# A change to a kernel

A Trainium2 kernel in Tile. Each change is traced through the code before it is run; then its result is given, and at the end why.

## The inputs

From the reference program:

~~~python
D_MODEL = 1024
BATCH = 1
SEQ = 2048
DEPTH = 2
CTX_LEN = 256
GRID_W = 64
MLA_HEADS = 4
QK_NOPE = 64
QK_ROPE = 32
V_DIM = 64
Q_LORA = 256
KV_LORA = 128
ATTN_W = MLA_HEADS * V_DIM
Q_BLOCK = 128
ROPE_BASE = 10000.0
AXIS_DIM = QK_ROPE // 2
AXIS_FREQS = AXIS_DIM // 2
CONV_W = 256
CONV_K = 31
FOURIER_W = 256
FOURIER_GROUPS = 4
FOURIER_GDIM = FOURIER_W // FOURIER_GROUPS
SGU_W = 256
SGU_GROUPS = 4
SGU_GDIM = SGU_W // SGU_GROUPS
CHUNK = 128
MIX_W = ATTN_W + CONV_W + FOURIER_W + SGU_W
Q_OFF = 0
KV_OFF = Q_OFF + Q_LORA
ROPE_OFF = KV_OFF + KV_LORA
CONV_OFF = ROPE_OFF + QK_ROPE
FOUR_OFF = CONV_OFF + 2 * CONV_W
SGU_OFF = FOUR_OFF + FOURIER_W
GATE_OFF = SGU_OFF + 2 * SGU_W
IN_DIM = GATE_OFF + MIX_W
RMS_EPS = 1e-6
LN_EPS = 1e-5
kernel_name = "hymba_style_mla_conformer_fnet_gmlp_dit"
_drawn_inputs = setup_inputs
def setup_inputs(seed: int = 0) -> dict:
    key = jax.random.key(seed)
    ks = iter(jax.random.split(key, 40))
    f32 = jnp.float32
    def nrm(shape, s):
        return jax.random.normal(next(ks), shape, f32) * s
    def gain(shape):
        return 1.0 + 0.02 * jax.random.normal(next(ks), shape, f32)
    L = DEPTH
    return {
        "x": nrm((BATCH, SEQ, D_MODEL), 1.0),
        "c": nrm((BATCH, D_MODEL), 1.0),
        "ctx": nrm((BATCH, CTX_LEN, D_MODEL), 1.0),
        "c_ctx": nrm((D_MODEL,), 1.0),
        "w_ada": nrm((L, D_MODEL, 3 * D_MODEL), 0.5 * D_MODEL ** -0.5),
        "b_ada": nrm((L, 3 * D_MODEL), 0.01),
        "norm_g": gain((L, D_MODEL)),
        "w_in": nrm((L, D_MODEL, IN_DIM), D_MODEL ** -0.5),
        "q_norm_g": gain((L, Q_LORA)),
        "w_uq": nrm((L, Q_LORA, MLA_HEADS * (QK_NOPE + QK_ROPE)), Q_LORA ** -0.5),
        "kv_norm_g": gain((L, KV_LORA)),
        "w_ukv": nrm((L, KV_LORA, MLA_HEADS * (QK_NOPE + V_DIM)), KV_LORA ** -0.5),
        "conv_w": nrm((L, CONV_K, CONV_W), CONV_K ** -0.5),
        "conv_b": nrm((L, CONV_W), 0.01),
        "conv_ln_g": gain((L, CONV_W)),
        "conv_ln_b": nrm((L, CONV_W), 0.01),
        "w_pw": nrm((L, CONV_W, CONV_W), CONV_W ** -0.5),
        "b_pw": nrm((L, CONV_W), 0.01),
        "w_fourier": nrm((L, FOURIER_W, FOURIER_W), FOURIER_W ** -0.5),
        "b_fourier": nrm((L, FOURIER_W), 0.01),
        "sgu_ln_g": gain((L, SGU_W)),
        "sgu_ln_b": nrm((L, SGU_W), 0.01),
        "w_s": nrm((L, SGU_GROUPS, CHUNK, CHUNK), 0.5 * CHUNK ** -0.5),
        "b_s": 1.0 + nrm((L, SGU_GROUPS, CHUNK), 0.1),
        "w_out": nrm((L, MIX_W, D_MODEL), MIX_W ** -0.5),
        "final_g": gain((D_MODEL,)),
    }
def setup_inputs(seed=0):
    import zlib
    import numpy as np
    out = dict(_drawn_inputs(seed))
    spreads = {}
    factors = {'ctx': 8.0,
     'c_ctx': 8.0,
     'b_ada': 6.647,
     'norm_g': 8.0,
     'q_norm_g': 8.0,
     'w_uq': 5.06,
     'kv_norm_g': 8.0,
     'conv_b': 64.0,
     'conv_ln_g': 60.936,
     'conv_ln_b': 200.0,
     'b_pw': 183.869,
     'b_fourier': 180.696,
     'sgu_ln_g': 8.0,
     'sgu_ln_b': 22.878,
     'b_s': 3.809,
     'final_g': 23.555}
    for name, (base, spread) in spreads.items():
        noise = np.random.default_rng([zlib.crc32(name.encode()), seed]).standard_normal(out[name].shape)
        drawn = base * np.exp(spread * noise) if base else spread * noise
        out[name] = __import__('jax').numpy.asarray(drawn.astype(out[name].dtype))
    for name, factor in factors.items():
        out[name] = (out[name] * factor).astype(out[name].dtype)
    return out
~~~

## The kernel

This version passes the check below. Parts that the changes do not touch are left out, as marked.

~~~python
import math
from contextlib import ExitStack
import numpy as np
import concourse.bass as bass
import concourse.tile as tile
from concourse import mybir
from concourse.masks import make_identity
F32 = mybir.dt.float32
F32R = mybir.dt.float32r
AF = mybir.ActivationFunctionType
ALU = mybir.AluOpType
AX = mybir.AxisListType
PSUM = bass.MemoryType.PSUM
DRAM = bass.MemoryType.DRAM
P = 128
L = 2
D = 1024
KT = D // P
T = 2048
C = 256
NTOK = T + C
SBS = [[(0, 384, 0), (384, 384, 384)], [(768, 384, 0), (1152, 384, 384)],
       [(1536, 256, 0), (1792, 256, 256), (T, C, 512)]]
SBW = 768
CBLK = [(0, 512), (512, 512), (1024, 512), (1536, 512), (T, C)]
LOW = -10 ** 7
WB, EB, EB2 = 20, 11, 6
H = 4
KC = 31
HALO = KC // 2
SCALE = 1.0 / math.sqrt(96.0)
RMS_EPS = 1e-6
LN_EPS = 1e-5
def _perm():
    r = np.arange
    rope = 384 + r(32)
    rot = 384 + (r(32) ^ 8)
    a = np.concatenate([r(256), rope, rot])
    b = np.concatenate([1440 + r(256), 256 + r(128)])
    cm = {
        "u": 1184 + r(256),
        "gs": 1696 + 768 + r(256),
        "c0": np.concatenate([416 + r(128), 672 + r(128)]),
        "c1": np.concatenate([544 + r(128), 800 + r(128)]),
        "f": 928 + r(256),
# ... lines 46 to 50 left out
CM_ORDER = ["u", "gs", "f", "c0", "c1", "ga", "gc", "gf"]
def _kmaj(w):
    l, k, n = w.shape
    return np.ascontiguousarray(w.reshape(l, k // P, P, n).transpose(0, 2, 1, 3))
def _vec(v):
    l, n = v.shape
    return np.ascontiguousarray(v.reshape(l, n // P, P).transpose(2, 0, 1))
def _tables():
# ... lines 59 to 69 left out
    cosq = np.ascontiguousarray(np.tile(cos.T, (4, 1)))
    sinq = np.ascontiguousarray(np.tile(sin.T, (4, 1)))
# ... lines 72 to 77 left out
    cd = np.ascontiguousarray(cd.transpose(1, 0, 2)).astype(f32)
    sc = 1.0 / math.sqrt(T)
    m = np.arange(512)
    j = np.arange(512)
    def tab(fn, rows, ks):
        return fn(2 * np.pi * ((rows[:, None] * ks[None]) % T) / T) * sc
    mo = np.where(m == 0, 512, m)
    ft = np.stack([
# ... lines 86 to 90 left out
    ft = np.ascontiguousarray(ft.reshape(4, 4, P, 512).transpose(0, 2, 1, 3)).astype(f32)
    alt = (np.where(j % 2 == 0, 1.0, -1.0) * sc).astype(f32)
    altr = np.ascontiguousarray(alt[None, :])
    altc = np.ascontiguousarray(alt[:P, None])
# ... lines 95 to 138 left out
class Kern:
    def __init__(self, tc, A, outT):
        self.tc = tc
        self.nc = tc.nc
        self.A = A
        self.outT = outT
        self.n = 0
        self.pse = self.np = self.ap = None
    def nm(self, s):
        self.n += 1
        return f"{s}_{self.n}"
    def t(self, pool, tag, shape, dt=F32, bufs=1):
        return pool.tile(shape, dt, tag=tag, name=self.nm(tag), bufs=bufs)
    XB = {"nx": 8, "nq": 2, "th": 8, "co": 3}
    def x(self, tag, w=384, dt=F32):
        pool = {"nx": self.np, "nq": self.np, "th": self.ap, "co": self.xp}[tag]
        return pool.tile([P, 384], dt, tag=tag, name=self.nm(tag), bufs=self.XB[tag])[:, :w]
    def st(self):
        return self.xp.tile([P, 8], F32, tag="st", name=self.nm("st"), bufs=24)
    def sq(self):
        return self.xp.tile([P, 256], F32, tag="sq", name=self.nm("sq"), bufs=5)
    def dg(self):
        return self.xp.tile([P, P], F32, tag="dg", name=self.nm("dg"), bufs=4)
    def bank(self, tag):
        return self.ps.tile([P, 512], F32, tag=tag, name=self.nm(tag), bufs=self.psb[tag])
    def psum(self, **bufs):
        if self.pse is not None:
            self.pse.close()
        self.pse = ExitStack()
        self.ps = self.pse.enter_context(self.tc.tile_pool(name=self.nm("psum"), bufs=1, space=PSUM, reuse_waits="tile"))
        self.psb = bufs
    def pool(self, name, side):
        return self.tc.tile_pool(name=name, bufs=1, reuse_waits="tile", side=side)
    def low(self):
        return self.tc.high_priority(LOW)
    def split(self, src, hi, lo):
        self.nc.scalar.copy(out=hi, in_=src)
        self.nc.vector.tensor_tensor(lo, src, hi.bitcast(F32), op=ALU.subtract)
    def mm3(self, out, ks, start=True, stop=True):
        n = len(ks)
        mm = self.nc.tensor.matmul
        for i, (lh, ll, rh, rl) in enumerate(ks):
            mm(out, lhsT=lh, rhs=rh, start=start and i == 0, stop=False)
            mm(out, lhsT=lh, rhs=rl, start=False, stop=False)
            mm(out, lhsT=ll, rhs=rh, start=False, stop=stop and i == n - 1)
    def rpow(self, out, in_):
        self.nc.gpsimd.tensor_tensor(out, in_, self.mhalf[:, :in_.shape[-1]], op=ALU.pow)
    def const(self, name, eng):
        src = self.A[name]
        tl = self.cp.tile(list(src.shape), F32, name="c_" + name)
        eng.dma_start(out=tl, in_=src)
        self.v[name] = tl
    def consts(self):
# ... lines 192 to 195 left out
        self.sil = cp.tile([P, KT, 2], F32, name="sil")
        nc.scalar.activation(out=self.sil, in_=self.v["cc"], func=AF.Silu)
        self.ident = cp.tile([P, P], F32, name="ident")
        make_identity(nc, self.ident)
        self.ones = cp.tile([P, P], F32, name="ones")
        nc.vector.memset(self.ones, 1.0)
        self.mhalf = cp.tile([P, 8], F32, name="mhalf")
        nc.vector.memset(self.mhalf, -0.5)
    def late_consts(self):
        for k in ("qg", "kvg", "sg", "sb", "cw", "cb", "clg", "clb", "bpw", "bf", "cd", "fg"):
            self.const(k, self.nc.gpsimd)
    def ada_alloc(self):
        self.adav = [self.cp.tile([P, 24, 2], F32, name=f"ada{l}") for l in range(L)]
        self.amul = [self.cp.tile([P, KT, 2], F32, name=f"amul{l}") for l in range(L)]
    def ada(self, l, pool, order, bufs, tag):
        nc = self.nc
        av, am = self.adav[l], self.amul[l]
        for m in order:
            w = self.t(pool, "wada", [P, KT, P], bufs=bufs)
            (nc.sync if m % 2 == 0 or l else nc.scalar).dma_start(out=w, in_=self.A["wada"][l, m])
            ps = self.bank(tag)
            for k in range(KT):
                nc.tensor.matmul(ps[:, :2], lhsT=w[:, k], rhs=self.sil[:, k], start=k == 0, stop=k == KT - 1)
            nc.vector.tensor_scalar(av[:, m], ps[:, :2], self.v["bada"][:, l, m:m + 1], None, op0=ALU.add)
            if 8 <= m < 16:
                k = m - 8
                nc.vector.tensor_scalar(am[:, k], av[:, m], 1.0, self.v["ng"][:, l, k:k + 1],
                                        op0=ALU.add, op1=ALU.mult)
            yield
    def rms_bcast(self, xs, w):
        nc = self.nc
        acc = None
        for k in range(KT):
            sq = self.x("nq", w)
            nc.scalar.activation(out=sq, in_=xs[k], func=AF.Square)
            if acc is not None:
                nc.vector.tensor_tensor(sq, acc, sq, op=ALU.add)
            acc = sq
        nt = w // P
        st = self.bank("pj")
        for t in range(nt):
            nc.tensor.matmul(st[:, t:t + 1], lhsT=acc[:, t * P:(t + 1) * P], rhs=self.ones[:, :1],
                             start=True, stop=True)
        ms, r = self.st(), self.st()
        nc.vector.tensor_scalar(ms[:, :nt], st[:, :nt], 1.0 / D, RMS_EPS, op0=ALU.mult, op1=ALU.add)
        self.rpow(r[:, :nt], ms[:, :nt])
        rb = self.bank("pj")
        for t in range(nt):
            dg = self.dg()
            nc.gpsimd.tensor_scalar(dg, self.ident, r[:, t:t + 1], None, op0=ALU.mult)
            nc.tensor.matmul(rb[:, t * P:(t + 1) * P], lhsT=self.ones, rhs=dg, start=True, stop=True)
        return rb[:, :w]
    def norm_sb(self, l, sb, xsrc, hp):
        nc = self.nc
        h = [tuple(self.t(hp, f"h{q}{k}", [P, SBW], F32R) for q in "hl") for k in range(KT)]
        for t0, w, c0 in sb:
            s = 1 if t0 == T else 0
            xs = []
            for k in range(KT):
                x = self.x("nx", w)
                nc.sync.dma_start(out=x, in_=xsrc(k, t0, w))
                xs.append(x)
            rb = self.rms_bcast(xs, w)
            for k in range(KT):
                y = xs[k]
                nc.vector.scalar_tensor_tensor(y, y, self.amul[l][:, k, s:s + 1], rb, op0=ALU.mult, op1=ALU.mult)
                hi, lo = (q[:, c0:c0 + w] for q in h[k])
                sh = self.adav[l][:, k, s:s + 1]
                nc.scalar.activation(out=hi, in_=y, func=AF.Identity, bias=sh)
                nc.vector.scalar_tensor_tensor(lo, y, sh, hi.bitcast(F32), op0=ALU.add, op1=ALU.subtract)
        return h
    def load_w(self, src, n, wp):
        nc = self.nc
        ws = []
        for k in range(KT):
            if k % 2 == 0:
                st = self.t(wp, "wst", [P, 2, 384], bufs=2)
                nc.sync.dma_start(out=st[:, :, :n], in_=src[:, k:k + 2, :])
            hi, lo = (self.t(wp, "w", [P, 384], F32R, WB)[:, :n] for _ in range(2))
            self.split(st[:, k % 2, :n], hi, lo)
            ws.append((hi, lo))
        return ws
    def layer_weights(self, l, lp):
        nc, A, v = self.nc, self.A, self.v
        def gsplit(src, g, tag):
            st = self.t(lp, "wst", [P, 2, 384], bufs=2).rearrange("p a b -> p (a b)")[:, :512]
            nc.gpsimd.dma_start(out=st, in_=src)
            hi, lo = (self.t(lp, tag + q, [P, 512], F32R) for q in "hl")
            nc.scalar.activation(out=hi, in_=st, func=AF.Copy, scale=g)
            nc.vector.scalar_tensor_tensor(lo, st, g, hi.bitcast(F32), op0=ALU.mult, op1=ALU.subtract)
            return hi, lo
        W = {"ukv": gsplit(A["wukv"][l], v["kvg"][:, l, 0:1], "uk")}
        qs = self.st()
        nc.vector.tensor_scalar(qs[:, 0:2], v["qg"][:, l], SCALE, None, op0=ALU.mult)
        W["uq"] = [gsplit(A["wuq"][l, :, k], qs[:, k:k + 1], f"uq{k}") for k in range(2)]
        ws = self.t(lp, "ws", [P, 4, P])
        nc.gpsimd.dma_start(out=ws, in_=A["wsT"][l])
        bs = self.t(lp, "bs", [P, 2, P])
        nc.gpsimd.dma_start(out=bs, in_=A["bs"][l])
        ps = self.bank("pj")
# ... lines 296 to 304 left out
    def put(self, src, dst):
        w = src.shape[-1]
        pr = src.shape[0]
        hi, lo = self.x("th", w, F32R)[0:pr], self.x("th", w, F32R)[0:pr]
        self.split(src, hi, lo)
        self.nc.sync.dma_start(out=dst[0], in_=hi.bitcast(F32))
        self.nc.sync.dma_start(out=dst[1], in_=lo.bitcast(F32))
    def tm_b(self, l, seg, h, w, W, S, M):
        nc, v = self.nc, self.v
        t0, bw, cl0 = seg
# ... lines 315 to 371 left out
        nc, A = self.nc, self.A
        t0, bw, cl0 = seg
# ... lines 374 to 416 left out
        def proj(m):
            ps = self.bank("pj")
            ms = slice(m * P, (m + 1) * P)
            self.mm3(ps[:, :bw], [(W["uq"][k][0][:, ms], W["uq"][k][1][:, ms], cs[k][0], cs[k][1])
                                  for k in range(2)])
            return ps[:, :bw]
        dst = (S["qrh"][:, t0:t0 + bw], S["qrl"][:, t0:t0 + bw])
        pr = proj(2)
# ... lines 425 to 438 left out
        t0, bw, c0 = seg
        def prod(m):
            ps = self.bank("mm")
            ms = slice(m * P, (m + 1) * P)
            self.mm3(ps[:, :bw], [(w[k][0][:, ms], w[k][1][:, ms], h[k][0][:, c0:c0 + bw], h[k][1][:, c0:c0 + bw])
                                  for k in range(KT)])
            return ps[:, :bw]
# ... lines 446 to 473 left out
    def phase_a(self, l, xsrc, S, hcur, h0, h1, lp, conv):
        A = self.A
        W = self.layer_weights(l, lp)
        for i, sb in enumerate(SBS):
            cmb = [g for g in sb if not (l == L - 1 and g[0] == T)]
            M = [self.t(lp, f"m{c}", [P, SBW]) for c in range(2)]
# ... lines 480 to 495 left out
    def fourier(self, l, S, p):
        nc, A, v = self.nc, self.A, self.v
        full = l < L - 1
        def T_(tag, shape, dt=F32, bufs=1):
            return self.t(p, tag, shape, dt, bufs)
        wc = []
# ... lines 502 to 559 left out
        for i in (0, 2):
# ... lines 561 to 577 left out
            for m in range(2):
# ... lines 579 to 582 left out
                if i == 0:
# ... lines 584 to 592 left out
                    e = self.st()
                    nc.vector.tensor_scalar(e[:, 0:1], ymid[:, m:m + 1], 1.0 / math.sqrt(T), bias,
                                            op0=ALU.mult, op1=ALU.add)
                    nc.vector.tensor_tensor(o[:, N2:N2 + 1], pe[:, 0:1], e[:, 0:1], op=ALU.add)
                else:
                    nc.vector.tensor_scalar(aa, psa[m], bias, None, op0=ALU.add)
                    nc.vector.tensor_tensor(o[:, 1:N2:2], aa, bb, op=ALU.add)
                    nc.vector.tensor_tensor(o[:, N - 1:N2:-2], aa, bb, op=ALU.subtract)
        for m in range(2):
            nc.sync.dma_start(out=S["four"][m * P:(m + 1) * P, 0:T], in_=outs[m])
        if not full:
            return
        fc = []
        for c in range(2):
            st = T_("fst", [P, 512], bufs=2)[:, :C]
            nc.sync.dma_start(out=st, in_=S["f"][c * P:(c + 1) * P, T:NTOK])
            hi, lo = T_("fh", [P, 512], F32R, 2)[:, :C], T_("fl", [P, 512], F32R, 2)[:, :C]
            self.split(st, hi, lo)
            fc.append((hi, lo))
        cxs, ycs = [], []
        for i in range(2):
            st = T_("fst", [P, 512], bufs=2)
            nc.sync.dma_start(out=st.rearrange("p (a b) -> p a b", b=C), in_=A["cx"][:, i])
            hi, lo = T_("fth", [P, 512], F32R, 4), T_("ftl", [P, 512], F32R, 4)
            self.split(st, hi, lo)
            cxs.append((hi, lo))
            ps = self.bank("hold")
            for t in range(2):
                sl = slice(t * P, (t + 1) * P)
                self.mm3(ps[:, t * 256:t * 256 + 256],
                         [(fc[k][0][:, sl], fc[k][1][:, sl], wc[i][0][:, k * 256:k * 256 + 256],
                           wc[i][1][:, k * 256:k * 256 + 256]) for k in range(2)])
            yh, yl = T_("yh", [P, 512], F32R, 4), T_("yl", [P, 512], F32R, 4)
            self.split(ps, yh, yl)
            ycs.append((yh, yl))
        for m in range(2):
            ps = self.bank("hold")
            ks = []
            for i in range(2):
                for t in range(2):
                    a = slice(t * 256 + m * P, t * 256 + m * P + P)
                    r = slice(t * 256, t * 256 + 256)
                    ks.append((ycs[i][0][:, a], ycs[i][1][:, a], cxs[i][0][:, r], cxs[i][1][:, r]))
            self.mm3(ps[:, :C], ks)
            o = T_("fb", [P, 512], bufs=3)[:, :C]
            nc.vector.tensor_scalar(o, ps[:, :C], bf[:, l, m:m + 1], None, op0=ALU.add)
            nc.sync.dma_start(out=S["four"][m * P:(m + 1) * P, T:NTOK], in_=o)
    def load_k(self, S, pool, pr):
        out = []
        for q in range(2):
            h = 2 * pr + q
            kk = []
            for part in "hl":
                k = self.t(pool, f"k{q}{part}", [96, NTOK], F32R)
                for c in range(0, NTOK, 1152):
                    s = slice(c, c + 1152)
                    self.nc.sync.dma_start(out=k[0:64, s].bitcast(F32), in_=S["kn" + part][64 * h:64 * h + 64, s])
                    self.nc.sync.dma_start(out=k[64:96, s].bitcast(F32), in_=S["kr" + part][:, s])
                kk.append(k)
            out.append(kk)
        return out
    def load_q(self, S, pool, h, q0):
        out = []
        for part in "hl":
            q = self.t(pool, "q" + part, [96, 256], F32R, 4)
            s = slice(q0, q0 + 256)
            self.nc.sync.dma_start(out=q[0:64].bitcast(F32), in_=S["qn" + part][64 * h:64 * h + 64, s])
            self.nc.sync.dma_start(out=q[64:96].bitcast(F32), in_=S["qr" + part][32 * h:32 * h + 32, s])
            out.append(q)
        return out
    def score_steps(self, p, job, kk, qq, q0):
        nc = self.nc
        tiles = []
        mx, nb, sm, rs = (self.st() for _ in range(4))
        qs = slice(q0, q0 + P)
        groups = [(0, 1024), (1024, 1024), (T, C)] if job.k0 == 0 else [(T, C)]
        n = len(groups)
        for i, (c0, w) in enumerate(groups):
            ps = self.ps.tile([P, 1024 if w > 512 else 512], F32, tag=f"s{w}", name=self.nm("s"),
                              bufs=2 if w > 512 else 1)
            for c in range(0, w, 512):
                v = min(512, w - c)
                a = c0 + c
                self.mm3(ps[:, c:c + v], [(qq[0][:, qs], qq[1][:, qs], kk[0][:, a:a + v], kk[1][:, a:a + v])])
                if c + v == w:
                    nc.vector.reduce_max(mx[:, i:i + 1], ps[:, :w], axis=AX.X)
                    tiles.append((ps, w))
                if i < n - 1 or c + v < w:
                    yield
        nc.vector.reduce_max(nb[:, 0:1], mx[:, :n], axis=AX.X, negate=True)
        es = []
        for i, (ps, w) in enumerate(tiles):
            e = self.t(p, f"e{w}", [P, w], bufs=EB if w > 512 else EB2)
            nc.scalar.activation(out=e, in_=ps[:, :w], func=AF.Exp, bias=nb[:, 0:1], accum_out=sm[:, i:i + 1])
            es += [e[:, k:k + P] for k in range(0, w, P)]
        nc.vector.reduce_sum(rs[:, 0:1], sm[:, :n], axis=AX.X)
        nc.vector.reciprocal(rs[:, 1:2], rs[:, 0:1])
        job.es.append((es, rs))
        yield
    def av_steps(self, p, vt, job):
        nc = self.nc
        dgs = []
        for j in range(4):
            dg = self.dg()
            nc.gpsimd.tensor_scalar(dg, self.ident, job.es[j][1][:, 1:2], None, op0=ALU.mult)
            dgs.append(dg)
        def product(kt, et):
            g = job.k0 // P + kt
            for q in range(2):
                h = 2 * job.p + q
                nc.tensor.matmul(job.o[64 * q:64 * q + 64, 0:256], lhsT=vt[:, g, 64 * h:64 * h + 64],
                                 rhs=et[:, 256 * q:256 * q + 256], start=kt == 0, stop=kt == job.nk - 1)
        pend = None
        for kt in range(job.nk):
            ps = self.bank("t")
            for j in range(4):
                nc.tensor.transpose(ps[:, j * P:(j + 1) * P], job.es[j][0][kt], self.ident)
            et = self.t(p, "et", [P, 512], bufs=3)
            if self.evac == "v":
                nc.vector.tensor_copy(et, ps)
            else:
                nc.scalar.copy(out=et, in_=ps)
            if pend is None:
                job.o = self.bank("o")
            else:
                product(*pend)
            pend = (kt, et)
            if kt == 1:
                rb = self.bank("t")
                for j in range(4):
                    q, t = j // 2, j % 2
                    nc.tensor.matmul(rb[64 * q:64 * q + 64, t * P:(t + 1) * P], lhsT=self.ones[:, :64], rhs=dgs[j],
                                     start=True, stop=True)
                rs = self.x("co", 256)
                nc.scalar.copy(out=rs, in_=rb[:, 0:256])
            if kt == job.nk - 1:
                product(*pend)
                nc.vector.tensor_tensor(rs, job.o[:, 0:256], rs, op=ALU.mult)
                nc.sync.dma_start(out=job.S["att"][job.p * P:(job.p + 1) * P, job.q0:job.q0 + 256], in_=rs)
            yield
    PLAN = ["ssvsasvv", "ssvsasavv"]
    def attention(self, l, S, p, vt, qpool, pr, keys, av, side):
        qs = list(range(0, T, 256)) + ([T] if l < L - 1 else [])
        for q0 in qs:
            job = Job()
            job.p, job.q0, job.S = pr, q0, S
            job.k0, klen = (0, NTOK) if q0 < T else (T, C)
            job.nk = klen // P
            job.es = []
            qq = [self.load_q(S, qpool, 2 * pr + q, q0) for q in range(2)]
            for j in range(4):
                sc = self.score_steps(p, job, keys[j // 2], qq[j // 2], (j % 2) * P)
                for c in self.PLAN[j % 2]:
                    if c == "s":
                        next(sc, None)
                    elif av is not None:
                        self.evac = c
                        next(av, None)
                for _ in sc:
                    pass
                side()
            if av is not None:
                for _ in av:
                    pass
            av = self.av_steps(p, vt, job)
        return av
    def load_wo(self, l, pool, ks):
        ws = []
        for k in ks:
            hi, lo = self.t(pool, f"woh{k}", [P, D], F32R), self.t(pool, f"wol{k}", [P, D], F32R)
            for c in (0, 512):
                st = self.t(pool, "wost", [P, 512], bufs=2)
                self.nc.sync.dma_start(out=st, in_=self.A["wout"][l, :, k, c:c + 512])
                self.split(st, hi[:, c:c + 512], lo[:, c:c + 512])
            ws.append((hi, lo))
        return ws
    def out_block(self, l, t0, xsrc, xdst, S, ws, p):
        nc = self.nc
        last = l == L - 1
        bw = 256
        s = 1 if t0 == T else 0
        sl = slice(t0, t0 + bw)
        ys = []
        for k in range(KT):
            br = self.t(p, "br", [P, bw], bufs=5)
            src = (S["att"], S["conv"], S["four"], S["ys"])[k // 2]
            nc.sync.dma_start(out=br, in_=src[(k % 2) * P:(k % 2) * P + P, sl])
            if k < 6:
                gt = self.t(p, "gt", [P, bw], bufs=4)
                nc.sync.dma_start(out=gt, in_=S["g"][k * P:(k + 1) * P, sl])
                nc.gpsimd.tensor_tensor(br, br, gt, op=ALU.mult)
            hi, lo = (self.t(p, "y" + q, [P, bw], F32R, 14) for q in "hl")
            self.split(br, hi, lo)
            ys.append((hi, lo))
        xn = []
        for m in range(KT):
            ms = slice(m * P, (m + 1) * P)
            x = self.t(p, "xn", [P, bw], bufs=12 if last else 5)
            nc.sync.dma_start(out=x, in_=xsrc(m, t0, bw))
            ps = self.bank("mm")[:, :bw]
            self.mm3(ps, [(ws[k][0][:, ms], ws[k][1][:, ms], ys[k][0], ys[k][1]) for k in range(KT)])
            nc.vector.scalar_tensor_tensor(x, ps, self.adav[l][:, 16 + m, s:s + 1], x, op0=ALU.mult, op1=ALU.add)
            if last:
                xn.append(x)
            else:
                nc.sync.dma_start(out=xdst(m, t0, bw), in_=x)
        if last:
            rb = self.rms_bcast(xn, bw)
            for m in range(KT):
                nc.vector.scalar_tensor_tensor(xn[m], xn[m], self.v["fg"][:, 0, m:m + 1], rb, op0=ALU.mult, op1=ALU.mult)
                nc.sync.dma_start(out=self.outT[m * P:(m + 1) * P, sl], in_=xn[m])
    def scratch(self, l):
        return {n: self.dr.tile(shape, F32, name=f"{n}{l}") for n, shape in (
            ("knh", [256, NTOK]), ("knl", [256, NTOK]), ("krh", [32, NTOK]), ("krl", [32, NTOK]),
            ("qnh", [256, NTOK]), ("qnl", [256, NTOK]), ("qrh", [P, NTOK]), ("qrl", [P, NTOK]),
            ("v", [P, NTOK // P, 256]), ("glu", [256, NTOK]), ("dw", [256, NTOK]), ("f", [256, NTOK]),
            ("ys", [256, NTOK]), ("g", [768, NTOK]), ("att", [256, NTOK]), ("conv", [256, NTOK]),
            ("four", [256, NTOK]))}
    def build(self):
        tc, nc, A = self.tc, self.nc, self.A
        with ExitStack() as es:
            self.cp = es.enter_context(self.pool("cst", "left"))
            self.dr = es.enter_context(tc.tile_pool(name="dr", bufs=1, space=DRAM))
            self.xp = es.enter_context(self.pool("work", "left"))
            cpool = es.enter_context(self.pool("conv", "left"))
            x1 = self.dr.tile([D, NTOK], F32, name="x1")
            def x0src(k, t0, w):
                r = slice(k * P, (k + 1) * P)
                return A["ctxT"][r, t0 - T:t0 - T + w] if t0 >= T else A["xT"][r, t0:t0 + w]
            def x1src(k, t0, w):
                return x1[k * P:(k + 1) * P, t0:t0 + w]
            self.psum(mm=3, hold=3, pj=2)
            self.consts()
            self.ada_alloc()
            S = self.scratch(0)
            h0 = self.pool("h0_0", "right")
            h0p = self.np = h0.__enter__()
            with self.pool("ada0", "right") as ap:
                for _ in self.ada(0, ap, [m for k in range(8) for m in (8 + k, k)], 8, "pj"):
                    pass
                self.late_consts()
                for _ in self.ada(0, ap, range(16, 24), 8, "pj"):
                    pass
            hcur = self.norm_sb(0, SBS[0], x0src, h0p)
            for l in range(L):
                xs = x0src if l == 0 else x1src
                conv = Conv(self, l, S, cpool)
                with self.pool(f"A{l}", "left") as lp, self.pool(f"h1_{l}", "right") as h1p:
                    self.ap = lp
                    self.phase_a(l, xs, S, hcur, h0p, h1p, lp, conv)
                h0.__exit__(None, None, None)
                k0 = self.pool(f"K0_{l}", "left")
                k0p = k0.__enter__()
                with self.pool(f"VQ{l}", "right") as vq:
                    vt = self.t(vq, "v", [P, NTOK // P, 256])
                    with self.pool(f"F{l}", "right") as p:
                        self.fourier(l, S, p)
                    keys = self.load_k(S, k0p, 0)
                    nc.sync.dma_start(out=vt, in_=S["v"][:, :, :])
                    self.psum(t=2, o=1)
                    with self.pool(f"B{l}", "right") as p:
                        bg = [conv.tail(p)]
                        if l + 1 < L:
                            bg.insert(0, self.ada(l + 1, p, range(24), 2, "t"))
                        def side():
                            while bg:
                                try:
                                    next(bg[0])
                                    return
                                except StopIteration:
                                    bg.pop(0)
                        av = self.attention(l, S, p, vt, vq, 0, keys, None, side)
                        k0.__exit__(None, None, None)
                        keys = self.load_k(S, p, 1)
                        wo = self.pool(f"W0_{l}", "left")
                        wop = wo.__enter__()
                        with self.low():
                            ws = self.load_wo(l, wop, range(4))
                        av = self.attention(l, S, p, vt, vq, 1, keys, av, side)
                        while bg:
                            side()
                        for i, _ in enumerate(av):
                            self.evac = "va"[i % 2]
                last = l == L - 1
                self.psum(mm=3, hold=3, pj=2)
                if not last:
                    h0 = self.pool(f"h0_{l + 1}", "right")
                    h0p = self.np = h0.__enter__()
                with self.pool(f"O{l}", "right") as p:
                    if last:
                        self.np = p
                    ws += self.load_wo(l, p, range(4, 8))
                    for t0 in list(range(0, T, 256)) + ([] if last else [T]):
                        self.out_block(l, t0, xs, x1src, S, ws, p)
                    if not last:
                        hcur = self.norm_sb(l + 1, SBS[0], x1src, h0p)
                        S = self.scratch(l + 1)
                wo.__exit__(None, None, None)
            self.pse.close()
class Job:
    pass
class Conv:
    def __init__(self, k, l, S, pool):
        self.k, self.l, self.S, self.p = k, l, S, pool
        self.blocks = CBLK if l < L - 1 else CBLK[:-1]
        self.next = 0
        self.w = None
    def avail(self, ntok):
        k = self.k
        while self.next < len(self.blocks):
            t0, w = self.blocks[self.next]
            need = t0 + w + HALO if t0 + w < T else t0 + w
            if need > ntok:
                break
            with k.low():
                self.taps(t0, w)
            self.next += 1
    def taps(self, t0, w):
        k, l, S = self.k, self.l, self.S
        nc, v = k.nc, k.v
        lo, hi = (0, T) if t0 < T else (T, NTOK)
        for c in range(2):
            win = k.t(self.p, "win", [P, 512 + 2 * HALO], bufs=2)
            a0, a1 = max(t0 - HALO, lo), min(t0 + w + HALO, hi)
            s = a0 - (t0 - HALO)
            e = s + a1 - a0
            if s > 0:
                nc.vector.memset(win[:, :s], 0.0)
            if e < w + 2 * HALO:
                nc.vector.memset(win[:, e:w + 2 * HALO], 0.0)
            nc.sync.dma_start(out=win[:, s:e], in_=S["glu"][c * P:(c + 1) * P, a0:a1])
            ac = k.t(self.p, "acc", [P, 512], bufs=2)[:, :w]
            nc.vector.tensor_scalar(ac, win[:, 0:w], v["cw"][:, l, c, 0:1], v["cb"][:, l, c:c + 1],
                                    op0=ALU.mult, op1=ALU.add)
            for t in range(1, KC):
                nc.vector.scalar_tensor_tensor(ac, win[:, t:t + w], v["cw"][:, l, c, t:t + 1], ac,
                                               op0=ALU.mult, op1=ALU.add)
            nc.sync.dma_start(out=S["dw"][c * P:(c + 1) * P, t0:t0 + w], in_=ac)
    def tail(self, pool):
        k, l, S = self.k, self.l, self.S
        nc, v = k.nc, k.v
        def x(tag, w=512, dt=F32, bufs=2):
            return k.t(pool, "c" + tag, [P, 512], dt, bufs)[:, :w]
        st = x("ac")
        nc.gpsimd.dma_start(out=st.rearrange("p (a b) -> p a b", b=256), in_=k.A["wpw"][l])
        wh, wl = x("wh", 512, F32R, 1), x("wl", 512, F32R, 1)
        k.split(st, wh, wl)
        for t0, w in self.blocks:
            acc = []
            for c in range(2):
                ac = x("ac", w)
                nc.sync.dma_start(out=ac, in_=S["dw"][c * P:(c + 1) * P, t0:t0 + w])
                acc.append(ac)
            zs = [x("z", w) for c in range(2)]
            for t in range(w // P):
                sl = slice(t * P, (t + 1) * P)
                ps = k.bank("t")
                for c in range(2):
                    nc.tensor.transpose(ps[:, c * P:(c + 1) * P], acc[c][:, sl], k.ident)
                bn, mv, r = k.st(), k.st(), k.st()
                nc.vector.bn_stats(out=bn[:, :6], in_=ps[:, 0:256])
                nc.vector.bn_aggr(out=mv[:, :2], in_=bn[:, :6])
                nc.vector.tensor_scalar(mv[:, 2:3], mv[:, 1:2], LN_EPS, None, op0=ALU.add)
                k.rpow(r[:, :1], mv[:, 2:3])
                yn = k.sq()
                nc.vector.tensor_scalar(yn, ps[:, 0:256], mv[:, 0:1], r[:, 0:1], op0=ALU.subtract, op1=ALU.mult)
                yield
                tr = k.bank("t")
                for c in range(2):
                    nc.tensor.transpose(tr[:, c * P:(c + 1) * P], yn[:, c * P:(c + 1) * P], k.ident)
                for c in range(2):
                    nc.vector.tensor_copy(zs[c][:, sl], tr[:, c * P:(c + 1) * P])
                yield
            ss = []
            for c in range(2):
                nc.scalar.activation(out=zs[c], in_=zs[c], func=AF.Silu, scale=v["clg"][:, l, c:c + 1],
                                     bias=v["clb"][:, l, c:c + 1])
                hi, lo = x("sh", w, F32R), x("sl", w, F32R)
                k.split(zs[c], hi, lo)
                ss.append((hi, lo))
            yield
            for m in range(2):
                ps = k.bank("t")
                k.mm3(ps[:, :w], [(wh[:, c * 256 + m * P:c * 256 + m * P + P],
                                   wl[:, c * 256 + m * P:c * 256 + m * P + P], ss[c][0], ss[c][1])
                                  for c in range(2)])
                o = acc[m]
                nc.vector.tensor_scalar(o, ps[:, :w], v["bpw"][:, l, m:m + 1], None, op0=ALU.add)
                nc.sync.dma_start(out=S["conv"][m * P:(m + 1) * P, t0:t0 + w], in_=o)
                yield
def kernel(**inputs):
    import concourse.bacc as bacc
    from concourse.bass_utils import run_bass_kernel_spmd
    arrays = pack(inputs)
    nc = bacc.Bacc("TRN2", target_bir_lowering=False, num_devices=1)
    A = {k: nc.dram_tensor(k, a.shape, mybir.dt.from_np(a.dtype), kind="ExternalInput").ap()
         for k, a in arrays.items()}
    outT = nc.dram_tensor("outT", (D, T), F32, kind="ExternalOutput").ap()
    with tile.TileContext(nc) as tc:
        Kern(tc, A, outT).build()
    r = run_bass_kernel_spmd(nc, [arrays], core_ids=[0])
    return np.ascontiguousarray(r.results[0]["outT"].T)[None]
~~~

## The check

Each version is built for the chip and then run in the instruction-level simulator with its race detector on. The run must end, and the outputs must be finite and agree with the reference within bounds. A version can fail by a data race, a semaphore race, a deadlock, NaN or inf, wrong values, a read of memory that it has not written, or a refusal by the build. The simulator fills memory that was never written with NaN and refuses most reads of bytes that still belong to an earlier tile. Tile gives a tile its slot at its first write; tiles of one tag take their slots in the order in which the code first writes them, while other ready work may be reordered; a deadlock over slots is found when the kernel is built.

## Change 1, to the kernel above

~~~diff
--- before.py
+++ after.py
@@ -24,7 +24,7 @@
 SBW = 768
 CBLK = [(0, 512), (512, 512), (1024, 512), (1536, 512), (T, C)]
 LOW = -10 ** 7
-WB, EB, EB2 = 20, 11, 6
+WB, EB, EB2 = 20, 27, 7
 H = 4
 KC = 31
 HALO = KC // 2
@@ -211,11 +211,15 @@
         nc = self.nc
         av, am = self.adav[l], self.amul[l]
         for m in order:
-            w = self.t(pool, "wada", [P, KT, P], bufs=bufs)
-            (nc.sync if m % 2 == 0 or l else nc.scalar).dma_start(out=w, in_=self.A["wada"][l, m])
+            ws = []
+            for i in range(2):
+                w = self.t(pool, "wada", [P, 4, P], bufs=bufs)
+                (nc.sync if m % 2 == 0 or l else nc.scalar).dma_start(
+                    out=w, in_=self.A["wada"][l, m, :, 4 * i:4 * i + 4])
+                ws.append(w)
             ps = self.bank(tag)
             for k in range(KT):
-                nc.tensor.matmul(ps[:, :2], lhsT=w[:, k], rhs=self.sil[:, k], start=k == 0, stop=k == KT - 1)
+                nc.tensor.matmul(ps[:, :2], lhsT=ws[k // 4][:, k % 4], rhs=self.sil[:, k], start=k == 0, stop=k == KT - 1)
             nc.vector.tensor_scalar(av[:, m], ps[:, :2], self.v["bada"][:, l, m:m + 1], None, op0=ALU.add)
             if 8 <= m < 16:
                 k = m - 8
@@ -665,25 +669,22 @@
         tiles = []
         mx, nb, sm, rs = (self.st() for _ in range(4))
         qs = slice(q0, q0 + P)
-        groups = [(0, 1024), (1024, 1024), (T, C)] if job.k0 == 0 else [(T, C)]
-        n = len(groups)
-        for i, (c0, w) in enumerate(groups):
-            ps = self.ps.tile([P, 1024 if w > 512 else 512], F32, tag=f"s{w}", name=self.nm("s"),
-                              bufs=2 if w > 512 else 1)
-            for c in range(0, w, 512):
-                v = min(512, w - c)
-                a = c0 + c
-                self.mm3(ps[:, c:c + v], [(qq[0][:, qs], qq[1][:, qs], kk[0][:, a:a + v], kk[1][:, a:a + v])])
-                if c + v == w:
-                    nc.vector.reduce_max(mx[:, i:i + 1], ps[:, :w], axis=AX.X)
-                    tiles.append((ps, w))
-                if i < n - 1 or c + v < w:
-                    yield
+        n = 5 if job.k0 == 0 else 1
+        for i in range(n):
+            a = job.k0 + 512 * i
+            w = min(512, NTOK - a)
+            ps = self.bank("s")
+            self.mm3(ps[:, :w], [(qq[0][:, qs], qq[1][:, qs], kk[0][:, a:a + w], kk[1][:, a:a + w])])
+            nc.vector.reduce_max(mx[:, i:i + 1], ps[:, :w], axis=AX.X)
+            tiles.append(ps[:, :w])
+            if i < n - 1:
+                yield
         nc.vector.reduce_max(nb[:, 0:1], mx[:, :n], axis=AX.X, negate=True)
         es = []
-        for i, (ps, w) in enumerate(tiles):
-            e = self.t(p, f"e{w}", [P, w], bufs=EB if w > 512 else EB2)
-            nc.scalar.activation(out=e, in_=ps[:, :w], func=AF.Exp, bias=nb[:, 0:1], accum_out=sm[:, i:i + 1])
+        for i, ps in enumerate(tiles):
+            w = ps.shape[-1]
+            e = self.t(p, f"e{w}", [P, w], bufs=EB if w == 512 else EB2)
+            nc.scalar.activation(out=e, in_=ps, func=AF.Exp, bias=nb[:, 0:1], accum_out=sm[:, i:i + 1])
             es += [e[:, k:k + P] for k in range(0, w, P)]
         nc.vector.reduce_sum(rs[:, 0:1], sm[:, :n], axis=AX.X)
         nc.vector.reciprocal(rs[:, 1:2], rs[:, 0:1])
@@ -729,9 +730,15 @@
                 product(*pend)
                 nc.vector.tensor_tensor(rs, job.o[:, 0:256], rs, op=ALU.mult)
                 nc.sync.dma_start(out=job.S["att"][job.p * P:(job.p + 1) * P, job.q0:job.q0 + 256], in_=rs)
-            yield
-    PLAN = ["ssvsasvv", "ssvsasavv"]
-    def attention(self, l, S, p, vt, qpool, pr, keys, av, side):
+            yield 1
+    PLAN = ["vvsvsssas", "vvsvssasas"]
+    def av_go(self, n=None):
+        while self.avq and (n is None or n > 0):
+            if next(self.avq[0], None) is None:
+                self.avq.pop(0)
+            elif n is not None:
+                n -= 1
+    def attention(self, l, S, p, vt, qpool, pr, keys, side):
         qs = list(range(0, T, 256)) + ([T] if l < L - 1 else [])
         for q0 in qs:
             job = Job()
@@ -745,17 +752,13 @@
                 for c in self.PLAN[j % 2]:
                     if c == "s":
                         next(sc, None)
-                    elif av is not None:
+                    else:
                         self.evac = c
-                        next(av, None)
-                for _ in sc:
-                    pass
+                        self.av_go(1)
                 side()
-            if av is not None:
-                for _ in av:
-                    pass
-            av = self.av_steps(p, vt, job)
-        return av
+                if j == 0 and self.avw is not None:
+                    self.avq.append(self.avw)
+            self.avw = self.av_steps(p, vt, job)
     def load_wo(self, l, pool, ks):
         ws = []
         for k in ks:
@@ -828,10 +831,10 @@
             h0 = self.pool("h0_0", "right")
             h0p = self.np = h0.__enter__()
             with self.pool("ada0", "right") as ap:
-                for _ in self.ada(0, ap, [m for k in range(8) for m in (8 + k, k)], 8, "pj"):
+                for _ in self.ada(0, ap, [m for k in range(8) for m in (8 + k, k)], 16, "pj"):
                     pass
                 self.late_consts()
-                for _ in self.ada(0, ap, range(16, 24), 8, "pj"):
+                for _ in self.ada(0, ap, range(16, 24), 16, "pj"):
                     pass
             hcur = self.norm_sb(0, SBS[0], x0src, h0p)
             for l in range(L):
@@ -849,7 +852,7 @@
                         self.fourier(l, S, p)
                     keys = self.load_k(S, k0p, 0)
                     nc.sync.dma_start(out=vt, in_=S["v"][:, :, :])
-                    self.psum(t=2, o=1)
+                    self.psum(s=5, t=2, o=1)
                     with self.pool(f"B{l}", "right") as p:
                         bg = [conv.tail(p)]
                         if l + 1 < L:
@@ -861,18 +864,21 @@
                                     return
                                 except StopIteration:
                                     bg.pop(0)
-                        av = self.attention(l, S, p, vt, vq, 0, keys, None, side)
+                        self.avq, self.avw = [], None
+                        self.attention(l, S, p, vt, vq, 0, keys, side)
                         k0.__exit__(None, None, None)
                         keys = self.load_k(S, p, 1)
                         wo = self.pool(f"W0_{l}", "left")
                         wop = wo.__enter__()
                         with self.low():
                             ws = self.load_wo(l, wop, range(4))
-                        av = self.attention(l, S, p, vt, vq, 1, keys, av, side)
+                        self.attention(l, S, p, vt, vq, 1, keys, side)
                         while bg:
                             side()
-                        for i, _ in enumerate(av):
-                            self.evac = "va"[i % 2]
+                        self.avq.append(self.avw)
+                        while self.avq:
+                            self.av_go(1)
+                            self.evac = "v" if self.evac == "a" else "a"
                 last = l == L - 1
                 self.psum(mm=3, hold=3, pj=2)
                 if not last:
@@ -932,12 +938,14 @@
         k, l, S = self.k, self.l, self.S
         nc, v = k.nc, k.v
         def x(tag, w=512, dt=F32, bufs=2):
-            return k.t(pool, "c" + tag, [P, 512], dt, bufs)[:, :w]
-        st = x("ac")
-        nc.gpsimd.dma_start(out=st.rearrange("p (a b) -> p a b", b=256), in_=k.A["wpw"][l])
+            return k.t(pool, "c" + tag, [P, 512 if tag[0] == "w" else 256], dt, bufs)[:, :w]
         wh, wl = x("wh", 512, F32R, 1), x("wl", 512, F32R, 1)
-        k.split(st, wh, wl)
-        for t0, w in self.blocks:
+        for c in range(2):
+            st = x("ac", 256)
+            nc.gpsimd.dma_start(out=st, in_=k.A["wpw"][l, :, c])
+            k.split(st, wh[:, c * 256:c * 256 + 256], wl[:, c * 256:c * 256 + 256])
+        w = 256
+        for t0 in range(0, NTOK if l < L - 1 else T, w):
             acc = []
             for c in range(2):
                 ac = x("ac", w)
~~~

### Trace

1. Hunks in order.
- `EB, EB2 = 27, 7`: slot counts of the exp tags in pool `B{l}`.
- `ada`: tag "wada" becomes two [P,4,P] tiles per `m`.
- `score_steps`: five one-bank PSUM tiles of tag "s". Tags are "e512" and "e256", and `mx`, `sm` use 5 columns.
- `av_steps` yields 1. New PLAN, `av_go`, `avq`, `avw`. Both drain loops are removed.
- `build`: ada bufs 16, `psum(s=5, t=2, o=1)`, final drain of `avq`.
- `Conv.tail`: 256-wide tiles and blocks, `wpw` loaded in halves.

2. `ada`. `lhsT=ws[k // 4][:, k % 4]`: k=0 reads half 0 row 0, k=5 reads half 1 row 1 (source row 5), k=7 reads source row 7. A tile is 2048 B, and 16 slots give the earlier 32 KiB. In the background call `bufs=2` and both halves are live, which is exactly 2. The next `m` waits only on matmuls written earlier.

3. PSUM. s=5, t=2, o=1 is 8 banks, and the Trainium skill, "PSUM — Partial Sum Buffer", gives 8 per partition. Chunks start at `a` = 0, 512, 1024, 1536 with w=512, then 2048 with w=256, ending at NTOK=2304. The context job has a=2048, w=256. Each `mm3` opens with start on its own bank. All five banks are held until their exps, and exactly five exist. `es` has 4·4+2=18 entries, equal to `nk`. `mx[:, :5]` fits the 8 columns of `st`.

4. Does each score generator finish now that `for _ in sc` is gone? With n=5 there are four yields in the loop and one at the end, so five `next` calls reach `job.es.append`. "vvsvsssas" has s at places 3,5,6,7,9, which is five. "vvsvssasas" has s at 3,5,6,8,10, also five. The fifth `next` emits chunk 4, the exps, the sum and the reciprocal. For n=1 the first `next` does everything.

5. av steps per job are 4+5+4+5=18, equal to `nk`. In `av_go`, an exhausted generator is popped without lowering `n`. av(J) is queued after j=0 of job J+1. It gets 5+4+5=14 steps (kt 0..13) in j=1..3. kt 14..17 come in j=0 of J+2, all before that round's last "s".

The context job in layer 0 is job 8, with nk=2.
- av(7) gets 14 steps in job 8.
- In pr=1, job 0', j=0 finishes av(7), then queues av(8).
- j=1 pops av(7), runs kt 0,1 of av(8), and empties the queue.
- Job 1' j=0 idles, then queues av(0').

At the end, `avq.append(self.avw)` and the `while` loop drain the last two. `av_steps` reads `vt` and `job`, not the keys, so closing `k0` leaves it sound.

6. Is "e512" with 27 slots enough? Job J, round j, chunk i has index 16J+4j+i. Chunk i is released by the transposes of kt=4i+3, that is kt 3, 7, 11, 15, for all four j. The exps of a round follow all its av steps.
- After J+1 j=0: job J holds 16, plus 4 gives 20.
- j=1, kt 0..4 done: J holds 12, plus 8 gives 20.
- j=2, kt to 8: 8+12=20.
- j=3, kt to 13: 4+16=20.
- J+2 j=0, kt to 17: 0+16+4=20.

A free pool needs 20 slots. Is a strict ring also safe, where index n reuses n−27? Take J=0.
- Job 1 j=2 writes 24..27. Tile 27 needs tile 0 (chunk 0), which is free.
- j=3 writes 28..31 and needs 1..4 = (j0,c1), (j0,c2), (j0,c3), (j1,c0).
- Tile 30 needs (j0,c3), released at kt 15, written only in job 2 j=0.

In that round "vvsv" puts kt 14 and 15 on the PE before the first "s". They need a "t" bank, `et`, `ident` and job 0's exps, none of which comes from tile 30. The evacuation is "v", on VectorE, so it does not queue behind the waiting exp on ScalarE.

The j=3 `reduce_sum` reads `sm` and waits on that exp. It precedes those copies in written order on VectorE, so a ring with fixed order would cycle. Tile, however, allocates slots from a free pool and may reorder ready work. With 20 live out of 27, tile 30 finds a free slot at its first write.

7. "e256" with 7 slots. Chunk 4 is read at kt 16,17. Job J holds 4 until J+2 j=0, and J+1 adds 4: j=0..3 give 5, 6, 7, 8. The exp of J+1 j=3 chunk 4 needs an eighth slot at its written place. The release comes from `transpose(..., job.es[j][0][kt], ...)` at kt=17 of job J, the "a" step in J+2 j=0.

Is that a cycle? Follow what kt 17 needs.
- Transposes 14..17 need "t" banks, freed by the `et` copies.
- `et` slots are freed by products into `job.o`, which is already held.
- The kt 17 transposes need bank kt 15 evacuated (VectorE) and nothing from the waiting exp.

The waiting exp holds one s bank and its `reduce_sum`. Job J+2 j=0 writes three more scores before the "a" step: s0, s1, s2 and s3 make four, using the four banks freed by exps 0..3. The fifth score comes after kt 17. So even in written order on the PE, kt 17 is reachable.

VectorE's copies for kt 14..16 are ready work and may pass the stalled `reduce_sum`, since the tags differ ("et" against "st"). In "st" the new `mx` follows `rs` in first-write order, so the new `reduce_max` waits, but kt 17 does not need it. `side()` tiles in tag "t" precede kt 14: conv's `ps` needs `bn`, an "st" tile first written after the stalled `rs`.
- That `ps` bank stays held, leaving one "t" bank.
- Each `side()` call allocates one "t" tile, so kt 14..17 can cycle through the other bank, each freed by its copy.
- kt 17's transposes release four e256 tiles, and the stalled exp runs.

The shortfall of one slot is a stall that reordering resolves.

8. "st" with 24 slots. `rs` lives until `dgs` at kt 0, after J+1 j=0. Live are 5 `rs`, 3 working score tiles and 3 from conv, far under 24. The "co" tile `rs` lives from kt 1 to kt 17, one at a time. The "o" bank of the next job follows the final multiply.

9. SBUF. The exp tags were 11·4096+6·1024=51200 B and become 27·2048+7·1024=62464 B, up 11264. Conv tags ac, z, sh, sl shrink by 8·1024=8192 B. "wada" shrinks by 4096 B in layer 0. The net is −1024 B in layer 0 and +3072 B in layer 1. The total cannot be formed, since `pack` and `phase_a` are partly left out.

10. `tail`. `wpw[l, :, c]` is [P,256] into columns c·256, matching the old `p (a b)` view. `t0` runs 0..2048 in layer 0 (nine blocks, covering `dw` to 2304) and 0..1792 in layer 1. This work is per token, so the block width leaves values unchanged. "cac" has 2 live tiles per block with 2 slots.

11. Weighing. Values, banks and indices close. The riskiest access is `e = self.t(p, f"e{w}", ...)` for w=256 at j=3, which wants slot 8 of 7. It is closed only by the kt 17 transposes being scheduled ahead, and these do not depend on it. A build deadlock follows if the scheduler fixes the queues before that. The 3 KiB growth is a smaller risk. A pass is forecast, narrowly.

Verdict before the run: it passes the check (chance of passing: 57 in 100).

### Result

The version deadlocked.

~~~text
DeadlockException: Deadlock detected!
Tile e256_3739_15472 (needed by I-15473, InstActivation from kernel.py::687) is waiting for a slot of tag 'e256' of pool 'B0' (bufs=7); all of that tag's slots are held by e256_3575_14917, e256_3607_15027, e256_3630_15114, e256_3663_15219, e256_3678_15268, e256_3704_15348, e256_3721_15412.
Tile cac_3770_15589 (needed by I-15590, InstDMACopy from kernel.py::952) is waiting for a slot of tag 'cac' of pool 'B0' (bufs=2); all of that tag's slots are held by cac_3748_15521, cac_3749_15523.
If the tiles on a line above must be live at the same time, raise bufs= for their tag or give some of them another tag.
  line 999, in kernel: with tile.TileContext(nc) as tc:
~~~

## Trying a fix

The e256 line names seven holders of seven slots. Name counts place 3739 in layer 0, second pair, context job, j=3; job 7' holds four, that job's j=0..2 three. Step 7 saw the eighth slot but relied on reordering. Here `while bg: side()` is written before kt 14..17 of job 7'. Its conv blocks take "t" tiles first: `tr` needs `yn`, whose "st" tiles follow the stalled `rs`. So kt 16 and 17, which free the slots, wait on the exp. cac_3770 is the next conv block (22 names after 3748) and only follows. `EB2 = 7` set it off. At a context job's j=0 the first "s" writes its exp before kt 16, 17: 4+4+1 live. A repair must supply nine slots; adding slots keeps the new schedule.

~~~diff
--- before.py
+++ after.py
@@ -25,5 +25,5 @@
 CBLK = [(0, 512), (512, 512), (1024, 512), (1536, 512), (T, C)]
 LOW = -10 ** 7
-WB, EB, EB2 = 20, 27, 7
+WB, EB, EB2 = 20, 26, 9
 H = 4
 KC = 31
~~~

Nine e256 slots cover the peak in written order; after kt 17 the context job needs eight. Two more slots cost 2·1024 B and one fewer e512 slot returns 2048 B, so the total matches the failing version. Step 6 counts 20 live e512 tiles, below 26. With the exp free, the conv blocks release their cac tiles. Remaining risks are an SBUF total not formed from the printed parts and a second fault past this deadlock; a pass is likely. Chance of passing: 85 in 100.

The patched version passed the check.

The run confirms that nine "e256" slots and 26 "e512" slots build and pass; it does not show that both numbers are needed, and the patched version was not run on a chip. The patch cures the fault for the check and gives up one "e512" slot. "A repair must supply nine slots" is too strong: nine is the written-order peak at a context job's j=0, and no run tried eight.

## Why change 1 failed

The deciding rule is Tile's: tiles of one tag are first written in code order. It is stated under "The check". The link that closes the cycle is `sm`, an "st" tile that the waiting exp itself writes, since `bn` must come after it.

The kernel before the change drained `av` inside the next job, so no release needed by a waiting exp stood behind `while bg`.

On a chip. The build stops while the instructions are being ordered, so no program exists and nothing reaches a chip.

The trace in hindsight. Step 7 found the shortfall, then closed it on "Each `side()` call allocates one "t" tile, so kt 14..17 can cycle through the other bank". That assumes one `side()` call between the stalled exp and kt 14, which holds inside `attention` only. Nor does every call take such a tile: the tail step that splits `zs` takes none. Job 7' of the second pair has no job J+2, so the release that step 7 puts in "J+2 j=0" is written only in the final drain. Step 5 described the final drain without the printed `while bg: side()` before it. In layer 0 the second call ends after 72 calls: 24 for `ada` and 48 of the tail's 63 steps. So 15 tail steps precede kt 14, among them a `tr` that depends on `bn`, which step 7 itself had called stalled. Step 11's "these do not depend on it" is false there for the same reason. Step 7's "three more scores" is also wrong, since "vvsvsssas" has four "s" before its "a", but the deadlock does not turn on it.

The peak of 8 is also low, because the context job's j=0 wants nine in written order. The space risk of step 11 did not occur: the patched version's exp tags take 62464 B, the total that step 9 gives, and it passed.

To carry over. When a change delays a consumer so that a tag needs more slots than `bufs` in written order, repeat the count for the short job and the loop's tail. List every tile of a shared tag written between the stalled write and the release.
